# A change to a kernel

A Trainium2 kernel in Tile. Each change is traced through the code before it is run; then its result is given, and at the end why.

## The inputs

From the reference program:

~~~python
D_MODEL = 1024
BATCH = 1
SEQ = 256
DEPTH = 1
CHUNK = 64
N_META = 16
BLOCK = math.gcd(N_META, CHUNK)
N_MIXERS = 2
N_LAYERS_A = (DEPTH + N_MIXERS - 1) // N_MIXERS
N_LAYERS_B = DEPTH // N_MIXERS
EPS = 1e-6
D_FF = 2816
A_HEADS = 8
A_DK = D_MODEL // 2 // A_HEADS
A_DV = D_MODEL // A_HEADS
A_CONV = 4
A_QK = A_HEADS * A_DK
A_V = A_HEADS * A_DV
A_COLS = 2 * A_QK + 2 * A_V + 2 * A_HEADS
B_HEADS = 8
B_DK = 128
B_DV = D_MODEL // B_HEADS
B_F = B_HEADS * B_DK
B_I = B_HEADS * B_DV
B_COLS = 2 * B_F + 2 * B_I
DEPTH_2 = 2
N_A_LAYERS = DEPTH_2 // 2
N_B_LAYERS = DEPTH_2 - N_A_LAYERS
NEG_INF = -1e30
GDN_QK_HEADS = 8
GDN_V_HEADS = 16
GDN_HEAD_DIM = 128
GDN_QK_DIM = GDN_QK_HEADS * GDN_HEAD_DIM
GDN_V_DIM = GDN_V_HEADS * GDN_HEAD_DIM
GDN_CONV_DIM = 2 * GDN_QK_DIM + GDN_V_DIM
GDN_IN_DIM = GDN_CONV_DIM + GDN_V_DIM + 2 * GDN_V_HEADS
GDN_CONV_WIDTH = 4
GDN_CHUNK = 64
SWA_Q_HEADS = 16
SWA_KV_HEADS = 4
SWA_GROUP = SWA_Q_HEADS // SWA_KV_HEADS
SWA_WINDOW = 128
def setup_inputs(seed=0):
    out = dict(first_inputs(seed))
    for name, value in second_inputs(seed + 1).items():
        if name != "x":
            out[name + "_2"] = value
    return out
def setup_inputs(seed=0):
    import zlib
    import numpy as np
    out = dict(_drawn_inputs(seed))
    spreads = {}
    factors = {'a_conv_b': 3.451,
     'a_norm_w_2': 4.205,
     'a_out_norm_w_2': 6.774,
     'kv_norm_w_2': 8.0,
     'b_norm_w_2': 8.0,
     'b_sinks_2': 197.091,
     'ffn_norm_w_2': 4.184,
     'ffn_conv_b_2': 4.063,
     'final_norm_w_2': 22.533,
     'rel_bias_table_2': 3.201}
    for name, (base, spread) in spreads.items():
        noise = np.random.default_rng([zlib.crc32(name.encode()), seed]).standard_normal(out[name].shape)
        drawn = base * np.exp(spread * noise) if base else spread * noise
        out[name] = jnp.asarray(drawn.astype(out[name].dtype))
    for name, factor in factors.items():
        out[name] = (out[name] * factor).astype(out[name].dtype)
    return out
~~~

## The kernel

This version passes the check below. Parts that the changes do not touch are left out, as marked.

~~~python
import math
from contextlib import ExitStack, contextmanager
import numpy as np
import concourse.bass as bass
import concourse.tile as tile
from concourse import mybir
from concourse._compat import with_exitstack
F32 = mybir.dt.float32
F32R = mybir.dt.float32r
I32 = mybir.dt.int32
AF = mybir.ActivationFunctionType
ALU = mybir.AluOpType
AX = mybir.AxisListType
PSUM = bass.MemoryType.PSUM
DRAM = bass.MemoryType.DRAM
D = 1024
KD = 8
NM = 16
SEQ = 256
TT = NM + SEQ
KF = 22
EPS = 1e-6
NEG = -1e30
G_COL = 0
AC_W = 96
AC_B = AC_W + 32
GC_W = AC_B + 8
FC_W = GC_W + 128
FC_B = FC_W + 2 * 132
# ... lines 30 to 36 stand in the diff
K_TRI = 128
K_ML = 256
NKC = 512
class Weave:
    def __init__(self, pe, dve):
        self.pe, self.fill_dve = pe, dve
        self.now = self.dve = self.block = self.pool = 0.0
        self.done, self.fillers, self.chains, self.active, self.delayed = set(), [], [], [], []
        self.free = [0.0] * 8
    def mark(self, *name):
        self.done.add(name)
    def work(self, d, after=0.0):
        self.dve = max(self.dve, self.now + after) + d
        return self.dve
    def later(self, gen, t):
        self.delayed.append([t, gen])
    def gate(self, depth):
        while self.now < self.free[-depth]:
            yield self.free[-depth]
    def step(self):
        while self.fillers:
            try:
                r = next(self.fillers[0])
            except StopIteration:
                self.fillers.pop(0)
                return True
            self.block = 1e9
            if r is None:
                self.now += self.pe
                self.work(self.fill_dve)
                return True
            if isinstance(r, float):
                self.block = r
            return False
        self.block = 1e9
        return False
    def advance(self, c, pool):
        try:
            cost, lat, d = next(c[1])
            self.now += cost
            c[0] = (self.work(d) if d else self.now) + lat
        except StopIteration:
            pool.remove(c)
    def need(self, name):
        while name not in self.done:
            ready = [c for c in self.delayed if c[0] <= self.now]
            if ready:
                self.advance(ready[0], self.delayed)
            elif not self.step():
                self.now = min([c[0] for c in self.delayed] + [self.block])
    def run(self, conc):
        while self.chains or self.active or self.delayed or self.fillers:
            for c in list(self.chains):
                if len(self.active) < conc and all(d in self.done for d in c[0]):
                    self.active.append([self.now, c[1]])
                    self.chains.remove(c)
            pick = None
            for pool in (self.delayed, self.active):
                for c in pool:
                    if pick is None and c[0] <= self.now:
                        pick = (c, pool)
            if pick is not None:
                self.advance(*pick)
            elif not self.step():
                self.now = min([c[0] for c in self.delayed + self.active] + [self.block])
@with_exitstack
def stack_kernel(ctx, tc, w, xt, cols, rows, gw, baw, rel, kc, kb, out):
    nc = tc.nc
    V, S, P_, T_ = nc.vector, nc.scalar, nc.gpsimd, nc.tensor
    const = ctx.enter_context(tc.tile_pool(name="const", bufs=1))
    wraw = ctx.enter_context(tc.tile_pool(name="wraw", bufs=4))
    wspl = ctx.enter_context(tc.tile_pool(name="wspl", bufs=5))
# ... lines 109 to 120 left out
    def after(first, then):
        tc.add_manual_dep(then.ins, first.ins.name,
                          mybir.DependencyInfo(mybir.DependencyClass.NoSync, mybir.DependencyReason.DATA),
                          reason="order")
    lastw, lastmm = [None], [None]
# ... lines 126 to 130 left out
    def load_half(u, raw=None):
        if raw is None:
            raw = whole.get(u)
            if raw is None:
                raw = wraw.tile([128, 1024], F32, name="raw", tag="raw")
            lastw[0] = nc.sync.dma_start(out=raw, in_=w[u // 2, :, (u % 2) * 1024:(u % 2) * 1024 + 1024])
# ... lines 137 to 140 left out
        hi = pool.tile([128, 1024], F32R, name="whi", tag="whi")
        lo = pool.tile([128, 1024], F32R, name="wlo", tag="wlo")
        for c in ((0, 512), (512, 1024)):
            S.copy(hi[:, c[0]:c[1]], raw[:, c[0]:c[1]])
# ... lines 145 to 149 left out
    def more_weights(first, tiles):
        with tc.tile_pool(name="wx", bufs=3) as pool:
            state["extra"], state["end"] = pool, (first + tiles) // 8
            yield
# ... lines 154 to 163 left out
    def wtile(base, i):
        t = base + i
        hf = t // 8
        u = hf
# ... lines 168 to 171 left out
        ahead(hf, u)
        hi, lo, _ = state["half"][hf]
# ... lines 174 to 182 left out
    raw0 = wraw.tile([128, 1024], F32, name="raw", tag="raw")
# ... lines 184 to 189 left out
        raws.append(wraw.tile([128, 1024], F32, name="raw", tag="raw"))
# ... lines 191 to 202 left out
    S.activation(out=dm0, in_=epsc[:, 0:1], func=AF.Silu)
# ... lines 204 to 245 left out
        V.tensor_scalar(out=t.bitcast(I32), in0=v.bitcast(I32), scalar1=1, scalar2=None,
                        op0=ALU.logical_shift_right)
        V.tensor_scalar(out=y.bitcast(I32), in0=t.bitcast(I32), scalar1=-1, scalar2=0x5f3759df,
                        op0=ALU.mult, op1=ALU.add)
# ... lines 250 to 255 left out
    def warm(ps, n, dep=None):
        for _ in range(n):
            ins = T_.matmul(ps[:, 0:128], ones, ones, start=True, stop=True)
            if dep is not None:
                after(dep, ins)
    class Norm:
# ... lines 262 to 266 left out
        def add(self, src, warm=True):
            a = self.acc[:, :self.T]
            if self.pe is not None:
                sq = wk.tile([128, TT], F32, name="sq", tag="sq", bufs=3)
                S.activation(out=sq[:, :self.T], in_=src, func=AF.Square)
# ... lines 272 to 275 left out
            elif self.n == 0:
                S.activation(out=a, in_=src, func=AF.Square)
            else:
                sq = wk.tile([128, TT], F32, name="sq", tag="sq", bufs=3)
                S.activation(out=sq[:, :self.T], in_=src, func=AF.Square)
# ... lines 281 to 288 left out
        def finish(self, half=False, act=True, fill=(0, 0)):
# ... lines 290 to 296 left out
            if pa is None:
                pa = ps_ax()
                for src in (self.acc, self.last):
                    for i, o in enumerate(offs):
                        ins = T_.matmul(pa[:, i:i + 1], src[:, o:o + 128], ones[:, 0:1],
                                        start=src is self.acc and i == 0, stop=src is self.last and i == n - 1)
                if fill[0]:
                    warm(pw, fill[0], ins)
# ... lines 305 to 314 left out
            for i, o in enumerate(offs):
                wd = NM if (T == TT and i == 0) else 128
                ins = T_.transpose(pb[:, o:o + wd], rt[:wd, i:i + 1].to_broadcast([wd, 128]), ident[:wd, :wd])
            if fill[1]:
                warm(pw, fill[1], ins)
            rb = wk.tile([128, TT], F32, name="rb", tag="rb", bufs=2)
            S.copy(rb[:, :T], pb[:, :T])
# ... lines 322 to 325 left out
        S.activation(out=xh[:, k, t0:], in_=hk, func=AF.Identity, scale=gcol(gi, k))
        V.scalar_tensor_tensor(out=xl[:, k, t0:], in0=hk, scalar=gcol(gi, k),
                               in1=xh[:, k, t0:].bitcast(F32), op0=ALU.mult, op1=ALU.subtract)
    def prep_full(k, gi, t0, rb):
# ... lines 330 to 332 left out
        V.scalar_tensor_tensor(out=xn[:, :T], in0=hk, scalar=gcol(gi, k), in1=rb[:, :T],
                               op0=ALU.mult, op1=ALU.mult)
        S.copy(xh[:, k, t0:], xn[:, :T])
        V.tensor_tensor(out=xl[:, k, t0:], in0=xn[:, :T], in1=xh[:, k, t0:].bitcast(F32), op=ALU.subtract)
# ... lines 337 to 341 left out
    def split(dh, dl, src):
        S.copy(dh, src)
        V.tensor_tensor(out=dl, in0=src, in1=dh.bitcast(F32), op=ALU.subtract)
    def down(base, kt, rhs, T, t0, post, fin, group=0, pss=None):
# ... lines 346 to 353 left out
        with tc.tile_pool(name="yg", bufs=1) as yp:
# ... lines 355 to 365 left out
    def ffn(base, T, t0, rb, conv, post, fin, group=4, gi=None):
        with tc.tile_pool(name="hid", bufs=1) as hp, more_weights(base, 66 * KD):
# ... lines 368 to 411 left out
    nc.gpsimd.dma_start(out=rowt, in_=bass.AP(tensor=rows.tensor, offset=rows.offset, ap=[[0, 128], [1, 64]]))
# ... lines 413 to 425 left out
    def lnsig(x, n, pool, dep=None):
        a = pool.tile([128, n], F32, name="lg_a")
        V.scalar_tensor_tensor(out=a, in0=x, scalar=-1.0, in1=x, op0=ALU.mult, op1=ALU.max)
        e = pool.tile([128, n], F32, name="lg_e")
        ins = S.activation(out=e, in_=a, func=AF.Exp, scale=-1.0)
        if dep is not None:
            after(dep, ins)
        V.tensor_scalar(out=a, in0=e, scalar1=2.0, scalar2=None, op0=ALU.add)
        V.reciprocal(a, a)
        y = pool.tile([128, n], F32, name="lg_y")
        V.tensor_tensor(out=y, in0=e, in1=a, op=ALU.mult)
        V.tensor_tensor(out=a, in0=y, in1=y, op=ALU.mult)
        V.tensor_scalar(out=e, in0=a, scalar1=1.0 / 17.0, scalar2=None, op0=ALU.mult)
        for d in (15, 13, 11, 9, 7, 5, 3):
            V.scalar_tensor_tensor(out=e, in0=e, scalar=1.0 / d, in1=a, op0=ALU.add, op1=ALU.mult)
        V.scalar_tensor_tensor(out=e, in0=e, scalar=1.0, in1=y, op0=ALU.add, op1=ALU.mult)
# ... lines 442 to 448 left out
    with tc.tile_pool(name="ml", bufs=1) as mp, tc.tile_pool(name="mw", bufs=2) as mq, more_weights(base, 32 * KD):
# ... lines 450 to 453 left out
        P_.memset(va[:, 0, :, 0:128], 0.0)
        P_.memset(va[:, :, :, 128:130], 1.0)
        wmt = [mp.tile([128, 256], F32, name=f"wm{i}") for i in range(4)]
        for t in wmt:
            P_.memset(t, 0.0)
# ... lines 459 to 474 left out
        def ev_v(m, ps):
# ... lines 476 to 481 left out
            S.copy(va[:, 1:3, m, 0:128], pt[:, 0:256].rearrange("p (a b) -> p a b", a=2))
            S.copy(va[:16, 0, m, 0:128], pt[:16, 256:384])
# ... lines 484 to 496 left out
        V.tensor_tensor(out=gr, in0=psg[:16, :TT], in1=rb[:16, :], op=ALU.mult)
# ... lines 498 to 502 left out
        V.tensor_tensor(out=g_sb, in0=pgt[:, 0:48].rearrange("p (a b) -> p a b", a=3),
                        in1=rowt[:, 0:16].unsqueeze(1).to_broadcast([128, 3, 16]), op=ALU.add)
# ... lines 505 to 509 left out
        V.tensor_scalar(out=fx, in0=fx, scalar1=0.0, scalar2=None, op0=ALU.min)
        V.scalar_tensor_tensor(out=lff, in0=lg, scalar=-2.0, in1=fx, op0=ALU.mult, op1=ALU.add)
# ... lines 512 to 523 left out
        V.scalar_tensor_tensor(out=G_[:16, 0, :], in0=psf[:16, 0:8], scalar=-1.0, in1=g_sb[:16, 0, 0:8],
                               op0=ALU.mult, op1=ALU.add)
        V.scalar_tensor_tensor(out=G_[:, 1:3, :], in0=psf[:, 8:24].rearrange("p (a b) -> p a b", a=2), scalar=-1.0,
                               in1=g_sb[:, 1:3, 0:8], op0=ALU.mult, op1=ALU.add)
# ... lines 528 to 536 left out
        V.tensor_tensor_scan(out=mt, data0=gt, data1=gt, initial=0.0, op0=ALU.max, op1=ALU.max)
# ... lines 538 to 545 left out
        def exp_after(ins):
            after(lastsilu[0], ins)
        def sc(hp):
# ... lines 549 to 551 left out
            for hd, pa in zip(hds, pas):
                for i in range(2):
                    T_.transpose(pa[:, i * 128:i * 128 + 128], M_[:, i, hd:hd + 1].to_broadcast([128, 128]), ident)
# ... lines 555 to 567 left out
                exp_after(S.activation(out=wx, in_=wx, func=AF.Exp, scale=-1.0))
                wm = wmt[hd % 4]
                exp_after(S.activation(out=wm[:16], in_=pa[:16, 0:256], func=AF.Exp, scale=-1.0, bias=G_[:16, 0, hd:hd + 1]))
                V.scalar_tensor_tensor(out=wm[:16], in0=pa[:16, 256:512], scalar=0.125, in1=wm[:16], op0=ALU.mult,
                                       op1=ALU.mult)
                V.scalar_tensor_tensor(out=wx, in0=pq[:, 0:384], scalar=0.125, in1=wx, op0=ALU.mult, op1=ALU.mult)
                wms[hd], wxs[hd] = wm, wx
        def num(hd):
            wm, wx = wms.pop(hd), wxs.pop(hd)
            pn = ps_mm()
            T_.matmul(pn[:, 0:130], wm[:, 0:128], va[:, 0, hd, :], start=True, stop=False)
            T_.matmul(pn[:, 0:130], wx[:, 0:128], va[:, 1, hd, :], start=False, stop=True)
            T_.matmul(pn[:, 256:386], wm[:, 128:256], va[:, 0, hd, :], start=True, stop=False)
            T_.matmul(pn[:, 256:386], wx[:, 128:256], va[:, 1, hd, :], start=False, stop=False)
            T_.matmul(pn[:, 256:386], wx[:, 256:384], va[:, 2, hd, :], start=False, stop=True)
            pnv = pn.rearrange("p (a b) -> p a b", a=2)
            dn = sm.tile([128, 2], F32, name="dn", tag="dn")
            V.tensor_copy(dn, pnv[:, :, 128])
            V.scalar_tensor_tensor(out=dn, in0=dn, scalar=-1.0, in1=dn, op0=ALU.mult, op1=ALU.max)
            V.scalar_tensor_tensor(out=dn, in0=dn, scalar=2.0, in1=em[:, :, hd], op0=ALU.mult, op1=ALU.max)
            V.reciprocal(dn, dn)
            hb = mq.tile([128, 2, 128], F32, name="hb", tag="hb")
            for i in range(2):
                S.activation(out=hb[:, i, :], in_=pnv[:, i, 0:128], func=AF.Copy, scale=dn[:, i:i + 1])
            pns[hd] = hb
        def fin_head(hd):
            hb = pns.pop(hd)
            pt = ps_ax()
            for i in range(2):
                T_.transpose(pt[:, i * 128:i * 128 + 128], hb[:, i, :], ident)
            y = mq.tile([128, 256], F32, name="my", tag="my")
            V.scalar_tensor_tensor(out=y, in0=ogs.pop(hd), scalar=1.0, in1=pt[:, 0:256], op0=ALU.add, op1=ALU.mult)
            split(hh[:, hd, :], hl[:, hd, :], y)
        def ogp(m):
            ps = proj_m(base, ogpos[m], KD, xrhs(NM), SEQ)
            t = wk.tile([128, TT], F32, name="ot", tag="fu0", bufs=3)
            V.tensor_tensor(out=t[:, :SEQ], in0=ps, in1=rb[:, NM:], op=ALU.mult)
            og = mq.tile([128, SEQ], F32, name="og", tag="og", bufs=6)
            S.activation(out=og, in_=t[:, :SEQ], func=AF.Tanh, scale=0.5)
            ogs[m] = og
        for i in range(4):
            kqp(4 + i)
            ogp(i)
        em = mp.tile([128, 2, 8], F32, name="em")
        V.tensor_tensor(out=em, in0=F_, in1=M_, op=ALU.add)
        exp_after(S.activation(out=em, in_=em, func=AF.Exp, scale=-1.0))
        V.tensor_scalar(out=em, in0=em, scalar1=2.0, scalar2=None, op0=ALU.mult)
        sc(0)
        for i in range(8):
            num(i)
            if i % 2 == 0:
                ogp(4 + i // 2)
                if i < 6:
                    sc(i // 2 + 1)
            if i:
                fin_head(i - 1)
        fin_head(7)
        base += 24 * KD
        down(base, 8, lambda k: (hh[:, k, :], hl[:, k, :]), SEQ, NM, (3, False), fin, group=4)
        base += 8 * KD
    _, rb = n2.finish()
# ... lines 629 to 635 stand in the diff
    gx_ = gvp.tile([128, 4096], F32, name="gx", tag="Vn")
    xg = gx_[:, 0:2048].rearrange("p (k t) -> p k t", k=KD)
    u0 = base // 8 + 66
    whole.update({u0: gx_[:, 2048:3072], u0 + 1: gx_[:, 3072:4096], u0 + 2: None, u0 + 3: None})
    def fin(m):
        S.activation(out=xg[:, m, :], in_=h[:, m, NM:], func=AF.Identity, scale=gcol(6, m))
        if m == 0:
            n3.append(Norm(SEQ, True))
        n3[0].add(h[:, m, NM:])
    ffn(base, SEQ, NM, rb, None, (5, True), fin)
    base += 66 * KD
    _, rb = n3[0].finish()
    n4 = Norm(SEQ)
    with tc.tile_pool(name="gd", bufs=1) as gp, tc.tile_pool(name="gw", bufs=2) as gq:
        def unit():
            return gp.tile([128, SEQ], F32, name="u1k", tag="u1k", bufs=55)
        def unit_r():
            return gp.tile([128, SEQ], F32R, name="u1k", tag="u1k", bufs=55)
        Vn = gvp.tile([128, 2, 16, 128], F32, name="Vn", tag="Vn")
        bat = unit()
        nc.gpsimd.dma_start(out=bat, in_=baw.rearrange("p a b -> p (a b)"))
        pss = ps_mm("mm")
        qT, kT = {}, {}
        def conv4(c, ps, scaled=True):
            if not scaled:
                zr = wk.tile([128, TT], F32, name="zr", tag="sq", bufs=3)[:, :SEQ]
                V.tensor_tensor(out=zr, in0=ps, in1=rb[:, :SEQ], op=ALU.mult)
                ps = zr
            wc = lambda tap: colt[:, GC_W + tap * 32 + c:GC_W + tap * 32 + c + 1]
            y = wk.tile([128, TT], F32, name="gy", tag="fu0", bufs=3)[:, :SEQ]
            S.activation(out=y, in_=ps, func=AF.Copy, scale=wc(3))
            for d in (1, 2, 3):
                V.scalar_tensor_tensor(out=y[:, d:], in0=ps[:, :SEQ - d], scalar=wc(3 - d), in1=y[:, d:],
                                       op0=ALU.mult, op1=ALU.add)
            return y
        pos = {km: i for i, km in enumerate(GD_ORDER)}
        fill = Weave(pe=0.32, dve=0.14)
        nfill = [0]
        def ps_fill(late):
            if not late:
                return ps_mm()
            nfill[0] += 1
            return ps_mm("st") if nfill[0] % 3 else ps_ax()
        tanh0 = [None]
        def tanh_silu(dst, y):
            t = wk.tile([128, TT], F32, name="vs", tag="fu1", bufs=2)[:, :SEQ]
            tanh0[0] = S.activation(out=t, in_=y, func=AF.Tanh, scale=0.5)
            V.scalar_tensor_tensor(out=dst, in0=t, scalar=1.0, in1=y, op0=ALU.add, op1=ALU.mult)
        def ev_qk(m, ps):
            y = conv4((m + 8) % 16, ps, m >= 4)
            dst = unit()
            (kT if m < 8 else qT)[m % 8] = dst
            tanh_silu(dst, y)
            t = fill.work(1.2 if m >= 4 else 1.55)
            fill.free.append(t)
            fill.later(sumsq(m, dst), fill.work(0.34, t + 0.6 - fill.now) + 0.3)
        def sumsq(m, src):
            sq = wk.tile([128, TT], F32, name="sq", tag="sq", bufs=3)
            S.activation(out=sq[:, :SEQ], in_=src, func=AF.Square)
            yield 0.0, 1.0, 0.0
            for i in range(2):
                T_.matmul(pss[:, i * 16 + m:i * 16 + m + 1], sq[:, i * 128:i * 128 + 128], ones[:, 0:1],
                          start=True, stop=True)
            fill.mark("q", m)
            yield 0.43, 0.0, 0.0
        def qkp(m):
            late = ("g",) in fill.done
            yield from fill.gate(3)
            ps = ps_fill(late)[:, :SEQ]
            b0 = base + pos["kq"[m // 8], m % 8] * KD
            for k in range(KD):
                mm3(ps, wtile(b0, k), xrhs(NM)(k), k == 0, k == KD - 1)
                yield
            ev_qk(m, ps)
        def vp(m):
            late = ("g",) in fill.done
            yield from fill.gate(3)
            ps = ps_fill(late)[:, :SEQ]
            b0 = base + pos["v", m] * KD
            for k in range(KD):
                mm3(ps, wtile(b0, k), xrhs(NM)(k), k == 0, k == KD - 1)
                yield
# ... lines 718 to 721 left out
            fill.later(vt(m, y), fill.work(0.34, t + 0.6 - fill.now) + 0.3)
        def vt(m, y):
            while ("n",) not in fill.done:
                yield 0.0, 0.5, 0.0
# ... lines 726 to 731 left out
            fill.mark("v", m)
            yield 0.43, 0.0, 0.0
        bar = gp.tile([32, SEQ], F32, name="bar")
        bab = gp.tile([128, 2, 32], F32, name="bab")
# ... lines 736 to 748 left out
        def gates():
            yield 0.0, 0.8, 0.0
# ... lines 751 to 754 left out
            yield 0.2, 0.3, 0.2
            fill.mark("b")
        ssk = gp.tile([128, 2, 8], F32, name="ssk")
        nq2 = gp.tile([128, 2, 8], F32, name="nq2")
        nk = gp.tile([128, 2, 8], F32, name="nk")
        nkh = gp.tile([128, 2, 8], F32, name="nkh")
        rk2 = gp.tile([128, 2, 8], F32, name="rk2")
        ax_ = gp.tile([128, 2, 16], F32, name="ax_")
        ea = gp.tile([128, 16], F32, name="ea")
        gg = gp.tile([128, 2, 16], F32, name="gg")
        bt = gp.tile([128, 2, 16], F32, name="bt")
        cc = gp.tile([128, 2, 16], F32, name="cc")
        cn = gp.tile([128, 2, 16], F32, name="cn")
        gc = gp.tile([128, 2, 16], F32, name="gc")
        gx = gp.tile([128, 16], F32, name="gx")
        def norms():
# ... lines 771 to 773 left out
            rk = rsqrt_dve(sskf, 16, gp)
# ... lines 775 to 777 left out
            fill.mark("n")
            yield 0.0, 0.0, 2.4
        def norms_q():
# ... lines 781 to 783 left out
            yield 0.0, 0.0, 0.1
            fill.mark("nq")
        def gates2():
            V.tensor_tensor(out=ax_, in0=bab[:, :, 16:32],
                            in1=rowt[:, 16:32].unsqueeze(1).to_broadcast([128, 2, 16]), op=ALU.add)
            axf = ax_.rearrange("p a b -> p (a b)")
            lg = lnsig(axf, 32, gp)
            V.tensor_scalar(out=axf, in0=axf, scalar1=0.0, scalar2=None, op0=ALU.max)
            V.scalar_tensor_tensor(out=axf, in0=lg, scalar=2.0, in1=axf, op0=ALU.mult, op1=ALU.add)
            after(tanh0[0], S.activation(out=ea, in_=rowt[:, 32:48], func=AF.Exp))
            V.scalar_tensor_tensor(out=gg, in0=ax_, scalar=-1.0, in1=ea.unsqueeze(1).to_broadcast([128, 2, 16]),
# ... lines 795 to 799 left out
            for i in range(2):
                V.tensor_tensor(out=cc[:, i, :].rearrange("p (a b) -> p a b", b=2),
                                in0=bt[:, i, :].rearrange("p (a b) -> p a b", b=2),
                                in1=rk2[:, i, :].unsqueeze(2).to_broadcast([128, 8, 2]), op=ALU.mult)
            V.tensor_scalar(out=cn, in0=cc, scalar1=-1.0, scalar2=None, op0=ALU.mult)
            yield 0.0, 1.5, 3.6
# ... lines 806 to 810 left out
            V.tensor_tensor(out=gx, in0=pgc[:, 32:48], in1=gc[:, 0, :], op=ALU.subtract)
            yield 0.3, 0.3, 0.2
            fill.mark("g")
        N21, A, zs, hhs, hls = {}, {}, {}, {}, {}
        def urows(g):
            t = ud[g // 16]
            return bass.AP(tensor=t.tensor, offset=t.offset + (g % 16) * UG, ap=[[128, 128], [UG, 2], [1, 128]])
        def zp(m):
            yield from fill.gate(3)
            ps = ps_fill(True)[:, :SEQ]
            b0 = base + pos["z", m] * KD
            for k in range(KD):
                mm3(ps, wtile(b0, k), xrhs(NM)(k), k == 0, k == KD - 1)
                yield
            t = wk.tile([128, TT], F32, name="zt", tag="fu1", bufs=2)[:, :SEQ]
            S.activation(out=t, in_=ps, func=AF.Tanh, scale=0.5)
            z = unit()
            V.scalar_tensor_tensor(out=z, in0=t, scalar=1.0, in1=ps, op0=ALU.add, op1=ALU.mult)
            zs[m] = z
            fill.free.append(fill.work(0.34, 0.7))
            fill.mark("z", m)
        def stage1(q8):
            kt, qt = kT.pop(q8), qT.pop(q8)
            pk = ps_mm("mm")
            T_.matmul(pk[:, 0:256], kt[:, 0:128], kt, start=True, stop=True)
            T_.matmul(pk[:, 256:384], kt[:, 128:256], kt[:, 128:256], start=True, stop=True)
            pq = ps_mm("mm")
            T_.matmul(pq[:, 0:256], kt[:, 0:128], qt, start=True, stop=True)
            T_.matmul(pq[:, 256:384], kt[:, 128:256], qt[:, 128:256], start=True, stop=True)
            pqm = gq.tile([128, 2, 128], F32, name="pqm", tag="pqm", bufs=1)
            V.tensor_tensor(out=pqm, in0=pq[:, 0:384].rearrange("p (a b) -> p a b", a=3)[:, 0:3:2, :],
                            in1=tri.unsqueeze(1).to_broadcast([128, 2, 128]), op=ALU.mult)
            U, A[q8], N21[q8] = [unit(), unit()], [unit(), unit(), unit()], unit()
            pgs = ps_mm("mm")
            for j in range(2):
                vh = 2 * q8 + j
                pg = pgs[:, j * 256:j * 256 + 256]
                for i in range(2):
                    T_.transpose(pg[:, i * 128:i * 128 + 128], gc[:, i, vh:vh + 1].to_broadcast([128, 128]), ident)
                dc = gq.tile([128, 384], F32, name="dc", tag="dc", bufs=2)
                for i in range(2):
                    S.activation(out=dc[:, i * 256:i * 256 + 128], in_=pg[:, i * 128:i * 128 + 128], func=AF.Relu,
                                 scale=-1.0, bias=gc[:, i, vh:vh + 1])
                S.activation(out=dc[:, 128:256], in_=pg[:, 128:256], func=AF.Exp, bias=gx[:, vh:vh + 1])
                dv = dc.rearrange("p (a b) -> p a b", a=3)[:, 0:3:2, :]
                S.activation(out=dv, in_=dv, func=AF.Exp, scale=-1.0)
                for i in range(2):
                    V.scalar_tensor_tensor(out=U[j][:, i * 128:i * 128 + 128], in0=pk[:, i * 256:i * 256 + 128],
                                           scalar=cn[:, i, vh:vh + 1], in1=dc[:, i * 256:i * 256 + 128],
                                           op0=ALU.mult, op1=ALU.mult)
                t = fill.work(0.8)
                fill.later(ustore(q8, j, U[j]), t + 0.5)
                V.tensor_tensor(out=N21[q8][:, j * 128:j * 128 + 128], in0=pk[:, 128:256], in1=dc[:, 128:256],
                                op=ALU.mult)
                V.tensor_tensor(out=A[q8][2][:, j * 128:j * 128 + 128], in0=pq[:, 128:256], in1=dc[:, 128:256],
                                op=ALU.mult)
                V.tensor_tensor(out=A[q8][j].rearrange("p (a b) -> p a b", a=2), in0=pqm, in1=dv, op=ALU.mult)
                fill.work(1.1)
                yield 0.86, 0.3, 0.0
        stored = [0]
        def ustore(q8, j, u):
# ... lines 872 to 878 stand in the diff
                while ("q", 8 + q8) not in fill.done:
# ... lines 880 to 939 stand in the diff
            r32 = unit()[:, 0:128].rearrange("p (g n) -> p g n", g=4)
            pr = ps_mm("mm")
            for b in (0, 64):
                for g in range(4):
                    ins = T_.matmul(pr[b + 32:b + 64, g * 32:g * 32 + 32], us(g, b, 32, b + 32, 32), X[b:b + 32, g, b:b + 32],
                                    start=True, stop=True)
# ... lines 946 to 952 stand in the diff
                for g in range(4):
                    T_.matmul(px[b:b + 32, g * 32:g * 32 + 32], r32[b + 32:b + 64, g, :],
                              Y[b + 32:b + 64, g, b + 32:b + 64], start=True, stop=True)
                for g in range(4 if b == 0 else 0):
                    T_.matmul(px[b + 32:b + 64, g * 32:g * 32 + 32], Y[b + 32:b + 64, g, b + 32:b + 64],
                              r32[b + 32:b + 64, g, :], start=True, stop=True)
# ... lines 959 to 971 stand in the diff
                T_.matmul(px[0:64, g * 64:g * 64 + 64], r64[64:128, g, :], Y[64:128, g, 64:128], start=True, stop=True)
            V.tensor_copy(Y[0:64, :, 64:128], px[0:64, 0:256].rearrange("p (g n) -> p g n", g=4))
            yield 0.43, 0.4, 0.3
            yield from solve(q8, Y)
        def solve(q8, Y):
            n21 = N21.pop(q8)
            pcs = [unit(), unit()]
            pc = [pcs[g // 2][:, (g % 2) * 128:(g % 2) * 128 + 128] for g in range(4)]
            fill.need(("v", 2 * q8))
            fill.need(("v", 2 * q8 + 1))
            pw = ps_mm("mm")
            for j in range(2):
                vh = 2 * q8 + j
                T_.matmul(pw[:, j * 128:j * 128 + 128], Y[:, 2 * j], Vn[:, 0, vh, :], start=True, stop=True)
                S.activation(out=pc[2 * j], in_=pw[:, j * 128:j * 128 + 128], func=AF.Copy,
                             scale=cc[:, 0, vh:vh + 1])
            yield 0.43, 1.0, 0.0
            pw2 = ps_mm("mm")
            for j in range(2):
                T_.matmul(pw2[:, j * 128:j * 128 + 128], n21[:, j * 128:j * 128 + 128], pc[2 * j],
                          start=True, stop=True)
            V.tensor_tensor(out=Vn[:, 1, 2 * q8:2 * q8 + 2, :], in0=Vn[:, 1, 2 * q8:2 * q8 + 2, :],
                            in1=pw2[:, 0:256].rearrange("p (a b) -> p a b", a=2), op=ALU.subtract)
            yield 0.43, 0.4, 0.34
            pw3 = ps_mm("mm")
            for j in range(2):
                vh = 2 * q8 + j
                T_.matmul(pw3[:, j * 128:j * 128 + 128], Y[:, 2 * j + 1], Vn[:, 1, vh, :], start=True, stop=True)
                S.activation(out=pc[2 * j + 1], in_=pw3[:, j * 128:j * 128 + 128], func=AF.Copy,
                             scale=cc[:, 1, vh:vh + 1])
            yield 0.43, 1.0, 0.0
            yield from outp(q8, pc)
        def outp(q8, pc):
            aa = A.pop(q8)
            po = ps_mm("mm")
            ss = sm.tile([128, 4], F32, name="ss", tag="ss")
            for j in range(2):
                o0 = j * 256
                T_.matmul(po[:, o0:o0 + 128], aa[j][:, 0:128], pc[2 * j], start=True, stop=True)
                T_.matmul(po[:, o0 + 128:o0 + 256], aa[2][:, j * 128:j * 128 + 128], pc[2 * j], start=True, stop=False)
                T_.matmul(po[:, o0 + 128:o0 + 256], aa[j][:, 128:256], pc[2 * j + 1],
                          start=False, stop=True)
            obs = [unit(), unit()]
            ob = [obs[g // 2][:, (g % 2) * 128:(g % 2) * 128 + 128] for g in range(4)]
            for g in range(4):
                S.activation(out=ob[g], in_=po[:, g * 128:g * 128 + 128], func=AF.Square,
                             accum_out=ss[:, g:g + 1])
            rv = sm.tile([128, 4], F32, name="rv", tag="rv")
            V.scalar_tensor_tensor(out=rv.rearrange("p (j i) -> p j i", j=2),
                                   in0=ss.rearrange("p (j i) -> p j i", j=2), scalar=4.0 / 128.0,
                                   in1=nq2[:, :, q8].unsqueeze(1).to_broadcast([128, 2, 2]),
                                   op0=ALU.mult, op1=ALU.add)
            ro = rsqrt_dve(rv, 4, sm)
            for g in range(4):
                S.activation(out=ob[g], in_=po[:, g * 128:g * 128 + 128], func=AF.Copy, scale=ro[:, g:g + 1])
            yield 1.28, 2.7, 1.2
            pt = ps_mm("mm")
            for g in range(4):
                T_.transpose(pt[:, g * 128:g * 128 + 128], ob[g], ident)
            for j in range(2):
                vh = 2 * q8 + j
                fill.need(("z", vh))
                y = gq.tile([128, 256], F32, name="gyo", tag="gyo", bufs=1)
                V.scalar_tensor_tensor(out=y, in0=pt[:, j * 256:j * 256 + 256], scalar=colt[:, WO_C:WO_C + 1],
                                       in1=zs.pop(vh), op0=ALU.mult, op1=ALU.mult)
                hhs[vh], hls[vh] = unit_r(), unit_r()
                split(hhs[vh], hls[vh], y)
            yield 0.85, 0.8, 1.5
            fill.mark("h", q8)
        base_o = base + 48 * KD
        def op_all():
            while any(("v", m) not in fill.done for m in range(16)):
                yield ("v",)
            acc = [ps_mm("st"), ps_mm("st"), ps_ax(), ps_ax()]
            pss = [acc[j // 2][:, (j % 2) * SEQ:(j % 2) * SEQ + SEQ] for j in range(KD)]
            for k in range(16):
                while ("h", k // 2) not in fill.done:
                    yield ("h", k // 2)
                for j in range(KD):
                    mm3(pss[j], wtile(base_o, KD * k + j), (hhs[k], hls[k]), k == 0 and j % 2 == 0, k == 15 and j % 2 == 1)
                    yield
            for j in range(KD):
                ev_o(j, pss[j])
        def ev_o(m, ps):
            V.tensor_tensor(out=h[:, m, NM:], in0=ps, in1=h[:, m, NM:], op=ALU.add)
            prep(m, 9, NM)
            n4.add(h[:, m, NM:])
        first()
        gen = {"k": qkp, "q": lambda m: qkp(8 + m), "v": vp, "z": zp}
        fill.fillers = [gen[kind](m) for kind, m in GD_ORDER[4:]] + [op_all()]
        fill.chains = [([("q", 4)], gates()), ([("q", m) for m in range(8)], norms()),
                       ([("q", m) for m in range(8, 16)], norms_q()), ([("n",), ("b",)], gates2()),
                       ([("g",)], front(0)), ([("s", 0)], invert(0)), ([("f", 0)], front(1)),
# ... lines 1065 to 1071 stand in the diff
        base += 64 * KD
    gv.close()
    _, rb = n4.finish()
    n5 = Norm(SEQ)
    def fin(m):
        prep(m, 7, NM)
        n5.add(h[:, m, NM:])
    bctx = ctx.enter_context(ExitStack())
    bp = bctx.enter_context(tc.tile_pool(name="bias", bufs=1))
    relt = bp.tile([32, 16], F32, name="relt")
    kbt = bp.tile([33, 384], F32, name="kbt")
    msk = bp.tile([16, 384], F32, name="msk")
    bv = bp.tile([16, 384], F32, name="bv")
    Tb = bp.tile([128, 16, 256], F32, name="Tb")
    bvd = gdr.tile([16, 16, 384], F32, name="bvd")
    def bias_in():
        nc.gpsimd.dma_start(out=relt, in_=rel)
        nc.gpsimd.dma_start(out=kbt, in_=kb)
        nc.gpsimd.dma_start(out=msk, in_=bass.AP(tensor=kb.tensor, offset=kb.offset + 32 * 384, ap=[[0, 16], [1, 384]]))
    def bias_rows():
        pb = ps_ax()
        T_.matmul(pb[:16, 0:384], relt, kbt[:32, :], start=True, stop=True)
        V.tensor_tensor(out=bv, in0=pb[:16, 0:384], in1=msk, op=ALU.add)
        nc.gpsimd.dma_start(out=bvd.rearrange("q h x -> h q x"), in_=bv.unsqueeze(1).to_broadcast([16, 16, 384]))
    pace = bp.tile([128, 16], F32, name="pace")
    def bias_tile(a):
        P_.tensor_copy(pace[:, a:a + 1], newest[0].bitcast(F32))
        nc.gpsimd.dma_start(out=Tb[8 * a:8 * a + 8], in_=bass.AP(
            tensor=bvd.tensor, offset=bvd.offset + (a % 2) * 8 * (16 * 384 - 1) + 127 - 16 * (a // 2), ap=[[16 * 384 - 1, 8], [384, 16], [1, 256]]))
    background[:] = [bias_in, lambda: None, bias_rows, lambda: None]
    for a in range(16):
        background += [lambda a=a: bias_tile(a)]
    ffn(base, SEQ, NM, rb, 0, None, fin, gi=9)
    base += 66 * KD
    rt, rb = n5.finish()
    n6 = Norm(SEQ)
    def fin(m):
        prep(m, 10, NM)
        n6.add(h[:, m, NM:])
    with more_weights(base, 20 * KD), tc.tile_pool(name="at", bufs=1) as ap_, tc.tile_pool(name="aw", bufs=2) as aq:
        kk = ap_.tile([128, 2, SEQ], F32, name="kk")
        vt = ap_.tile([128, 2, 256], F32, name="vt")
        hh = ap_.tile([128, 8, SEQ], F32R, name="ahh")
        hl = ap_.tile([128, 8, SEQ], F32R, name="ahl")
        def ev_kv(m, ps):
            if m < 2:
                V.tensor_tensor(out=kk[:, m, :], in0=ps, in1=rb[:, :SEQ], op=ALU.mult)
            else:
                t = wk.tile([128, TT], F32, name="vtt", tag="fu0", bufs=3)[:, :SEQ]
                S.copy(t, ps)
                pt = ps_ax()
                for i in range(2):
                    T_.transpose(pt[:, i * 128:i * 128 + 128], t[:, i * 128:i * 128 + 128], ident)
                for i in range(2):
                    S.activation(out=vt[:, i, (m - 2) * 128:(m - 2) * 128 + 128], in_=pt[:, i * 128:i * 128 + 128],
                                 func=AF.Copy, scale=rt[:, i:i + 1])
        proj(base, 4, KD, xrhs(NM), SEQ, ev_kv, group=4)
        base += 4 * KD
        for k in range(KD):
            prep(k, 8, NM)
        qts, pts = {}, {}
# ... lines 1133 to 1137 left out
        def hq_of(m, hf):
            return (m if m < 4 else m + 4) + 4 * hf
        def sco(m):
# ... lines 1141 to 1144 left out
            for c0, c1, i, n in ((0, 128, 0, 128), (128, 384, 1, 256)):
                for hf in range(2):
                    pr = slice(64 * hf, 64 * hf + 64)
                    T_.matmul(pq[hf][:, c0:c1], qt[pr, 128 * i:128 * i + 128], kk[pr, (h0 + 4 * hf) // 8, 0:n],
                              start=True, stop=True)
            for hf in range(2):
                hq, ps_ = h0 + 4 * hf, pq[hf]
# ... lines 1152 to 1156 left out
                V.reduce_max(out=mx[:, hf, 0:1], in_=s[:, 0:128], axis=AX.X)
                V.reduce_max(out=mx[:, hf, 1:2], in_=s[:, 128:384], axis=AX.X)
# ... lines 1159 to 1162 left out
            for hf in range(2):
                hq = h0 + 4 * hf
                sk = rowt[:, 48 + hq:49 + hq]
                s = ss[hf]
                V.tensor_scalar(out=nm[:, hf, :], in0=mx[:, hf, :], scalar1=sk, scalar2=-1.0,
                                op0=ALU.max, op1=ALU.mult)
                S.activation(out=s[:, 0:128], in_=s[:, 0:128], func=AF.Exp, bias=nm[:, hf, 0:1],
                             accum_out=dn[:, hf, 0:1])
                S.activation(out=s[:, 128:384], in_=s[:, 128:384], func=AF.Exp, bias=nm[:, hf, 1:2],
                             accum_out=dn[:, hf, 1:2])
                S.activation(out=es[:, hf, :], in_=nm[:, hf, :], func=AF.Exp, bias=sk)
# ... lines 1174 to 1176 left out
        def pv(m):
            ss, dn = pts.pop(m)
            pTs = []
            for hf in range(2):
                pt = ps_ax()
                for i in range(3):
                    T_.transpose(pt[:, i * 128:i * 128 + 128], ss[hf][:, i * 128:i * 128 + 128], ident)
                pT = aq.tile([128, 384], F32, name="pT", tag="pT", bufs=3)
                S.copy(pT, pt[:, 0:384])
                pTs.append(pT)
            po = ps_mm("mm" if m >= 6 else None)
            for hf in range(2):
                kv = hq_of(m, hf) // 4
                v0 = vt[:, 0, kv * 64:kv * 64 + 64]
                v1 = vt[:, 1, kv * 64:kv * 64 + 64]
                pT = pTs[hf]
                o0 = hf * 64
# ... lines 1194 to 1196 left out
            on = aq.tile([128, 256], F32, name="on", tag="on", bufs=2)
            V.tensor_tensor(out=on.rearrange("p (n f d) -> p n f d", n=2, f=2),
                            in0=po[:, 0:256].rearrange("p (n f d) -> p n f d", n=2, f=2),
                            in1=dn.rearrange("p f n -> p n f").unsqueeze(3).to_broadcast([128, 2, 2, 64]),
                            op=ALU.mult)
            px = ps_ax()
            for i in range(2):
                T_.transpose(px[:, i * 128:i * 128 + 128], on[:, i * 128:i * 128 + 128], ident)
            S.copy(hh[:, m, :], px[:, 0:256])
            V.tensor_tensor(out=hl[:, m, :], in0=px[:, 0:256], in1=hh[:, m, :].bitcast(F32), op=ALU.subtract)
# ... lines 1207 to 1227 left out
    with tc.tile_pool(name="fo", bufs=1) as fp:
# ... lines 1229 to 1232 left out
        for k in (0, 1, 2, 3, 6, 7):
            V.scalar_tensor_tensor(out=o[k // 2][:, k % 2, :], in0=h[:, k, NM:], scalar=gcol(11, k), in1=n7.pb[:, :SEQ],
                                   op0=ALU.mult, op1=ALU.mult)
            if k < 2:
                P_.tensor_tensor(out=o[2][:, k, :], in0=o[2][:, k, :], in1=rb[:, :SEQ], op=ALU.mult)
# ... lines 1238 to 1320 left out
~~~

## The check

Each version is built for the chip and then run in the instruction-level simulator with its race detector on. The run must end, and the outputs must be finite and agree with the reference within bounds. A version can fail by a data race, a semaphore race, a deadlock, NaN or inf, wrong values, a read of memory that it has not written, or a refusal by the build. The simulator fills memory that was never written with NaN and refuses most reads of bytes that still belong to an earlier tile. Tile gives a tile its slot at its first write; tiles of one tag take their slots in the order in which the code first writes them, while other ready work may be reordered; a deadlock over slots is found when the kernel is built.

## Change 1, to the kernel above

~~~diff
--- before.py
+++ after.py
@@ -30,7 +30,7 @@
 WO_C = FC_B + 88
 NCOL = WO_C + 1
 LOOK = 3
-INVERT_COST = 55.0
+INVERT_COST = 34.0
 GD_ORDER = [(kind, m) for kind, a, b in (("k", 0, 8), ("q", 0, 4), ("z", 0, 8), ("q", 4, 8), ("z", 8, 16), ("v", 0, 16))
             for m in range(a, b)]
 K_ID = 0
@@ -629,7 +629,7 @@
     gdr = ctx.enter_context(tc.tile_pool(name="gdr", bufs=1, space=DRAM))
     UG = 4 * 129 * 32
     ud = [gdr.tile([16, UG], F32, name=f"ud{i}") for i in range(2)]
-    xyd = [gdr.tile([64, 32, 64], F32, name=f"xyd{i}") for i in range(2)]
+    xyd = [gdr.tile([2, 64, 2, 512], F32, name=f"xyd{i}") for i in range(2)]
     n3 = []
     gv = ctx.enter_context(ExitStack())
     gvp = gv.enter_context(tc.tile_pool(name="gv", bufs=1))
@@ -872,7 +872,11 @@
             (nc.gpsimd if q8 < 4 else nc.scalar).dma_start(out=urows(4 * q8 + 2 * j), in_=u)
             stored[0] += 1
             if stored[0] % 8 == 0:
-                fill.mark("s", stored[0] // 8 - 1)
+                hf = stored[0] // 8 - 1
+                yield 0.0, 4.0, 0.0
+                bload(2 * hf)
+                bload(2 * hf + 1)
+                fill.mark("s", hf)
             yield 0.0, 0.0, 0.0
         def front(hf):
             for q8 in range(4 * hf, 4 * hf + 4):
@@ -880,60 +884,71 @@
                     yield 0.0, 0.5, 0.0
                 yield from stage1(q8)
             fill.mark("f", hf)
-        B = gp.tile([128, 32, 32], F32, name="B", tag="B")
-        Z = gp.tile([128, 32, 32, 2], F32, name="Z", tag="Z")
-        P_.memset(Z, 0.0)
-        P_.memset(Z.rearrange("p a b t -> p (a b t)")[:, 0:2048:66], 1.0)
-        tmp = gp.tile([128, 256], F32, name="tmp")
+        Bs = [gp.tile([128, 32, 32], F32, name=f"B{i}", tag=f"B{i}") for i in range(2)]
+        Zs = [gp.tile([128, 1024], F32, name=f"Z{i}", tag=f"Z{i}") for i in range(2)]
+        for z in Zs:
+            P_.memset(z, 0.0)
+            for par in range(2):
+                P_.memset(z[64 * par:64 * par + 64, 16 * par:512:33], 1.0)
+        tmp = gp.tile([128, 144], F32, name="tmp")
         lastinv = [None]
-        xyt = [gp.tile([128, 4, 256], F32, name=f"XY{i}") for i in range(3)]
+        xyt = [gp.tile([128, 2, 4, 128], F32, name=f"XY{i}") for i in range(2)]
         for t in xyt:
             P_.memset(t, 0.0)
+        def bload(q):
+            for par in range(2):
+                p0 = 64 * par + 32 * (q % 2)
+                (nc.gpsimd if q < 2 and par == 0 else nc.scalar).dma_start(out=Bs[q // 2][p0:p0 + 32], in_=bass.AP(
+                    tensor=ud[q // 2].tensor, offset=ud[q // 2].offset + 32 * (q % 2) * 129 * 32,
+                    ap=[[129 * 32, 32], [128, 32], [1, 32]]))
         def invert(hf):
-            p0 = 64 * hf
-            pr = slice(p0, p0 + 64)
-            X, Y = Z[pr, :, :, 0], Z[pr, :, :, 1]
-            nc.gpsimd.dma_start(out=B[pr], in_=bass.AP(tensor=ud[hf].tensor, offset=ud[hf].offset,
-                                                     ap=[[129 * 32, 64], [128, 32], [1, 32]]))
+            B, z = Bs[hf], Zs[hf]
+            X = z[:, 0:512].rearrange("p (i c) -> p i c", c=16)
+            Y = z[:, 512:1024].rearrange("p (c i) -> p c i", c=16)
             first = None
             for i in range(31):
-                n = 31 - i
-                t = tmp[pr, 0:n * (i + 1)].rearrange("p (r j) -> p r j", r=n)
-                ins = P_.tensor_tensor(out=t, in0=X[:, i, 0:i + 1].unsqueeze(1).to_broadcast([64, n, i + 1]),
-                                 in1=B[pr, i, i + 1:32].unsqueeze(2).to_broadcast([64, n, i + 1]), op=ALU.mult)
+                n, w = 31 - i, i // 2 + 1
+                t = tmp[:, 0:n * w].rearrange("p (r j) -> p r j", r=n)
+                ins = P_.tensor_tensor(out=t, in0=X[:, i, 0:w].unsqueeze(1).to_broadcast([128, n, w]),
+                                 in1=B[:, i, i + 1:32].unsqueeze(2).to_broadcast([128, n, w]), op=ALU.mult)
                 if first is None and lastinv[0] is not None:
                     after(lastinv[0], ins)
                 first = ins
-                P_.tensor_tensor(out=X[:, i + 1:32, 0:i + 1], in0=X[:, i + 1:32, 0:i + 1], in1=t, op=ALU.add)
-            lastinv[0] = P_.tensor_copy(Y, X.rearrange("p i j -> p j i"))
-            nc.gpsimd.dma_start(out=xyd[hf], in_=Z[pr].rearrange("p a b t -> p a (b t)"))
-            fill.pool = max(fill.pool, fill.now + 6.0) + INVERT_COST
-            yield 0.0, fill.pool + 6.0 - fill.now, 0.0
+                P_.tensor_tensor(out=X[:, i + 1:32, 0:w], in0=X[:, i + 1:32, 0:w], in1=t, op=ALU.add)
+            lastinv[0] = P_.tensor_copy(Y, X.rearrange("p i c -> p c i"))
+            for par in range(2):
+                nc.gpsimd.dma_start(out=xyd[hf][par], in_=z[64 * par:64 * par + 64].rearrange("p (t e) -> p t e", t=2))
+            fill.pool = max(fill.pool, fill.now + 8.0) + INVERT_COST
+            yield 0.0, fill.pool + (15.0, 9.0)[hf] - fill.now, 0.0
             fill.mark("i", hf)
         turn = [0.0]
         def levels(q8):
+            t = max(fill.now, turn[0])
+            turn[0] = t + 5.0
+            yield 0.0, t - fill.now, 0.0
             u = [unit(), unit()]
             for j in range(2):
                 nc.sync.dma_start(out=u[j], in_=urows(4 * q8 + 2 * j))
-            t = max(fill.now, turn[0])
-            turn[0] = t + 5.0
-            yield 0.0, t - fill.now, 0.0
-            if q8 < 6:
-                XY = xyt[q8 % 3]
-            elif q8 == 6:
-                XY = gp.tile([128, 4, 256], F32, name="XY", tag="B")
-                P_.memset(XY, 0.0)
+            if q8 in (0, 1, 6, 7):
+                XY = xyt[q8 % 2]
             else:
-                XY = gp.tile([128, 2048], F32, name="XY", tag="Z")[:, 0:1024].rearrange("p (g c) -> p g c", g=4)
-                P_.memset(XY, 0.0)
+                XY = gp.tile([128, 2, 4, 128], F32, name="XY", tag=("B0", "Z0", "B1", "Z1")[q8 - 2])
+                (V if q8 < 4 else P_).memset(XY, 0.0)
             src = xyd[q8 // 4]
+            def part(par, a, t, ap):
+                return bass.AP(tensor=src.tensor, offset=src.offset + (par * 64 + 16 * (q8 % 4) + a) * 1024 + t * 512, ap=ap)
             for a in range(4):
-                ins = nc.sync.dma_start(out=XY[32 * a:32 * a + 32, :, 64 * a:64 * a + 64], in_=bass.AP(
-                    tensor=src.tensor, offset=src.offset + (16 * (q8 % 4) + a) * 2048,
-                    ap=[[64, 32], [4 * 2048, 4], [1, 64]]))
-                after(lastw[0], ins)
-            xyv = XY.rearrange("p g (c t) -> p g c t", t=2)
-            X, Y = xyv[:, :, :, 0], xyv[:, :, :, 1]
+                r0 = 32 * a
+                for par in range(2):
+                    c0 = r0 + 16 * par
+                    if a < 3:
+                        ins = nc.sync.dma_start(out=XY[r0:r0 + 32, 0, :, c0:c0 + 16],
+                                                in_=part(par, a, 0, [[16, 32], [4 * 1024, 4], [1, 16]]))
+                        after(lastw[0], ins)
+                    ins = nc.sync.dma_start(out=XY[r0 + par:r0 + 32:2, 1, :, r0:r0 + 32],
+                                            in_=part(par, a, 1, [[32, 16], [4 * 1024, 4], [1, 32]]))
+                    after(lastw[0], ins)
+            X, Y = XY[:, 0], XY[:, 1]
             yield 0.0, 3.0, 0.0
             def us(g, r0, nr, c0, ncl):
                 return u[g // 2][r0:r0 + nr, (g % 2) * 128 + c0:(g % 2) * 128 + c0 + ncl]
@@ -946,7 +961,8 @@
                     if b == 0 and g == 0:
                         after(lastmm[0], ins)
             for b in (32, 96):
-                S.copy(r32[b:b + 32], pr[b:b + 32, 0:128].rearrange("p (g n) -> p g n", g=4))
+                S.copy(r32[b:b + 32].rearrange("p g (c t) -> p g c t", t=2),
+                       pr[b:b + 32, 0:128].rearrange("p (g t c) -> p g c t", g=4, t=2))
             yield 0.5, 0.9, 0.0
             px = ps_mm("mm")
             for b in (0, 64):
@@ -959,13 +975,15 @@
             for b in (0, 64):
                 V.tensor_copy(Y[b:b + 32, :, b + 32:b + 64], px[b:b + 32, 0:128].rearrange("p (g n) -> p g n", g=4))
                 if b == 0:
-                    V.tensor_copy(X[32:64, :, 0:32], px[32:64, 0:128].rearrange("p (g n) -> p g n", g=4))
+                    V.tensor_copy(X[32:64, :, 0:32].rearrange("p g (t c) -> p g c t", t=2),
+                                  px[32:64, 0:128].rearrange("p (g c t) -> p g c t", g=4, t=2))
             yield 1.0, 0.4, 0.8
             r64 = unit().rearrange("p (g n) -> p g n", g=4)
             pr = ps_mm("mm")
             for g in range(4):
                 T_.matmul(pr[64:128, g * 64:g * 64 + 64], us(g, 0, 64, 64, 64), X[0:64, g, 0:64], start=True, stop=True)
-            S.copy(r64[64:128], pr[64:128, 0:256].rearrange("p (g n) -> p g n", g=4))
+            S.copy(r64[64:128].rearrange("p g (b c t) -> p (g b) c t", b=2, t=2),
+                   pr[64:128, 0:256].rearrange("p (g b t c) -> p (g b) c t", g=4, b=2, t=2))
             yield 0.43, 0.7, 0.0
             px = ps_mm("mm")
             for g in range(4):
@@ -1065,7 +1083,7 @@
                        ([("s", 1), ("s", 0)], invert(1))]
         for q8 in range(8):
             cond = [("i", q8 // 4)]
-            if 3 <= q8 < 6:
+            if q8 >= 6:
                 cond.append(("h", q8 - 3))
             fill.chains.append((cond, levels(q8)))
         fill.run(6)
~~~

### Trace

**Step 1. Inventory.**
- `INVERT_COST` goes 55 to 34. It feeds only the Weave clock.
- `xyd` becomes `[2, 64, 2, 512]`: parity, matrix, X or Y, 512 values.
- `ustore` yields 4.0, then issues `bload(2 * hf)` and `bload(2 * hf + 1)` before marking `("s", hf)`.
- `B` and `Z` become `Bs[2]` and `Zs[2]`, tags B0, B1, Z0, Z1. `tmp` has 144 columns and `xyt` has two tiles.
- `invert` runs on 128 partitions, with the columns of one matrix split by parity over the two partition halves.
- `levels` waits for its turn before `unit()`, picks tiles anew and loads by parity.
- Three evacuations (r32, X, r64) permute columns.
- The `("h", q8 - 3)` condition now applies to q8 of 6 and 7.

**Step 2. Does bload fill every B partition with the right matrix?** A row g of `ud` has UG = 16512 = 4 * 4128 elements. Diagonal block a starts at 32a * 129 = 4128a, so matrix m = 4g + a starts at 4128m. For hf=0, q=0 writes partitions 0-31 and 64-95 from matrices 0-31, and q=1 writes 32-63 and 96-127 from offset 32 * 4128. For hf=1, q=2 and q=3 do the same on `Bs[1]` and `ud[1]`. Partition 64*par + m holds matrix m. The last element is 63*4128 + 31*128 + 31 = 264063, below 16 * 16512 = 264192. All 128 partitions are written.

**Step 3. Can bload be traced before the eighth store?** `stored[0]` reaches 8 after that `dma_start`, `hf` is taken before the yield, and the loads follow. The reads are therefore traced after the stores and Tile records the DRAM read-after-write. `invert(hf)` needs `("s", hf)`, marked after the loads. The scalar queue may stall on the stores, but they do not depend on it in return: u was computed by earlier instructions.

**Step 4. Identity.** Element (i, j=2c+par) sits at 16i + c = 33c + 16par. For par=0 the slice `0:512:33` gives 0..495, 16 elements. For par=1 it gives 16..511, again 16. These are exactly the diagonals, over a zeroed tile.

**Step 5. Does the narrower w lose or add terms?** At i=0, w=1: par 0 has column 0, par 1 has column 1 whose row-0 value is 0, so it adds zero. At i=15, w=8: par 0 reaches column 14 and par 1 column 15, all nonzero columns. At i=30, n=1, w=16: every column, column 31 being zero there. The size n*w peaks at i=14 with 17*8 = 136, and i=16 gives 135. Both fit in 144. Operands are all SBUF on GpSimd starting at partition 0, and each Q7 core reads only its own partitions.

**Step 6. Transposed copy and store.** `Y[c, i] = X[i, c]`, at 512 + 32c + i, disjoint from X. The store sends `z[64*par...]` as [64, 2, 512] into `xyd[hf][par]` of the same shape. Matrix m of parity par starts at (64par + m) * 1024.

**Step 7. Load into XY.** `part` gives (par*64 + 16*(q8%4) + a)*1024 + 512t; the g step of 4*1024 is four matrices. For X, rows step 16 and 16 values land in columns r0 + 16par + c: [32, 4, 16] on both sides. For Y, 16 rows step 32 and land in partitions r0 + par + 2c: for a=3, par=1 they are 97, 99, ..., 127, sixteen of them. Is a two-partition step legal? It lies in dim 0; the Trainium skill's DMA page warns against partition steps in later dims, and its dim-0 one-row limit is stated for compute engines. The destination avoids the warned form.

**Step 8. X of block 3 is not loaded. Is it read?** r32 reads `X[b:b+32, g, b:b+32]` for b = 0 and 64, blocks 0 and 2. r64 reads `X[0:64, g, 0:64]`, blocks 0 and 1. Block 3 is never read.

**Step 9. Column orders.** In `pr`, columns come as 16t + c. The r32 copy puts them at 2c + t, natural. `px[32:64]` is natural, and its copy into X puts column 2c+t at 16t+c, matching the loaded blocks. r64 reads `(g b t c)` and writes `32b + 2c + t`. Here g stride 64 equals b count 2 times 32, so `(g b)` merges into one step of 32. Y and both r operands are natural for the next products. Each access has partition plus three free dims, with fp32 into SBUF. Values agree.

**Step 10. Tile reuse.** q8=2..5 take B0, Z0, B1, Z1, each 1024 fp32 like the first occupants. q8=2 and 3 wait for `("i", 0)`, by when the last accesses of `Bs[0]` and `Zs[0]` are traced. q8=4 and 5 wait for `("i", 1)`. No old accessor comes after the new first write, so the release cannot cycle. All four are memset before the loads.

**Step 11. xyt reuse by 6 and 7.** q8=6 rewrites `xyt[0]`, used by q8=0, after only `("h", 3)`. Could levels(0) still have untraced reads? Turns are 5.0 apart, `run` picks the earlier active chain first, and a `need` inside one chain advances no other active chain. Chain 3 starts 15 units behind on the same steps, so chain 0 finishes first. The same holds for 7 against 1 with `("h", 4)`. Stale contents: every nonzero region that is read is rewritten, and `X[0:32, 32:64]` and lower Y were never made nonzero.

**Step 12. Slots of u1k, 55.** With all fronts done, A and N21 hold 32 and zs up to 16, so 48. A levels chain adds 2 (u), then up to 4 with r32 and r64, then about 2 for pcs, and ends at minus 2. Earlier the u pair was taken before the turn wait; now it comes after, which lowers the count. Lifting the h condition lets chain 3 start without h0, but at spacing 5.0. Three overlapping chains give about 48+2+3+2 = 55. Is there a burst in which a long `need(("v", ...))` lets chains 1-3 all take u? By the printed costs a v pair takes about 5.1, near the turn spacing, and inversion ends around the time z finishes, so a large burst looks unlikely. The exact clock includes omitted lines, so this stays a residual risk.

**Step 13. Space.** Before: B 4096, Z 8192, tmp 1024, xyt 12288, sum 25600. After: 8192, 8192, 576, 8192, sum 25152. It shrinks.

**Step 14. Manual edges.** `after(lastinv[0], ins)` and `after(lastw[0], ins)` point from already traced instructions to new ones, so by themselves they close no cycle.

**Step 15. Weighing.** The layout algebra closes throughout. The riskiest new access is the rewrite of `xyt[0]` by levels(6), closed by `cond.append(("h", q8 - 3))` together with the in-order turns. The main remaining danger is a slot deadlock in u1k if the Weave order bursts, which the numbers do not favour. The forecast is a pass.

Verdict before the run: it passes the check (chance of passing: 83 in 100).

### Result

The version passed the check. It also gave the right result on a Trainium2 chip.

## Why change 1 passed

A near version deadlocked:

~~~text
DeadlockException: Deadlock detected!
Tile u1k_9101 (needed by I-9103, InstDMACopy from kernel.py::928) is waiting for a slot of tag 'u1k' (without tag= or offset=, a tile's tag is its name) of pool 'gd' (bufs=55); all of that tag's slots are held by u1k_7411, u1k_7457, u1k_7497, u1k_7520, u1k_7521, u1k_7522, u1k_7523, u1k_7565, u1k_7566, u1k_7567, u1k_7568, u1k_7611, u1k_7612, u1k_7613, u1k_7614, u1k_7657, u1k_7658, u1k_7659, u1k_7660, u1k_7692, u1k_7729, u1k_7767, u1k_7805, u1k_7910, u1k_8031, u1k_8032, u1k_8033, u1k_8034, u1k_8107, u1k_8108, u1k_8109, u1k_8110, u1k_8208, u1k_8209, u1k_8210, u1k_8211, u1k_8243, u1k_8279, u1k_832 [cut]
[cut]
~~~

From that version to this one:

~~~diff
--- before.py
+++ after.py
@@ -31,5 +31,5 @@
 NCOL = WO_C + 1
 LOOK = 3
-INVERT_COST = 51.0
+INVERT_COST = 34.0
 GD_ORDER = [(kind, m) for kind, a, b in (("k", 0, 8), ("q", 0, 4), ("z", 0, 8), ("q", 4, 8), ("z", 8, 16), ("v", 0, 16))
             for m in range(a, b)]
@@ -924,10 +924,10 @@
         turn = [0.0]
         def levels(q8):
+            t = max(fill.now, turn[0])
+            turn[0] = t + 5.0
+            yield 0.0, t - fill.now, 0.0
             u = [unit(), unit()]
             for j in range(2):
                 nc.sync.dma_start(out=u[j], in_=urows(4 * q8 + 2 * j))
-            t = max(fill.now, turn[0])
-            turn[0] = t + 5.0
-            yield 0.0, t - fill.now, 0.0
             if q8 in (0, 1, 6, 7):
                 XY = xyt[q8 % 2]
~~~

The place where this could most easily break is the 55-slot `u1k` tag. With both fronts done, `A` and `N21` hold 8 × 4 = 32 tiles, and `zs` holds up to 16, which makes 48.

When `("i", 0)` is marked, chains 0 to 3 all become runnable, since only `if q8 >= 6:` adds a condition and `fill.run(6)` admits six. In the near version each chain ran `u = [unit(), unit()]` and its loads before the turn yield. Four chains then want 8 tiles, and 48 + 8 = 56 exceeds 55. The slots return only when later steps of those chains have finished, and those steps first write further `u1k` tiles, which take their slots behind the waiting one, so Tile finds a deadlock.

The message fits: an `InstDMACopy` needs a tile of `u1k`, and all 55 slots are held. By the header of the second hunk, line 928 of the near version is `nc.sync.dma_start(out=u[j], in_=urows(4 * q8 + 2 * j))`, so the waiting tile is one of a `u` pair. The list of holders is cut, so the split into 48 long-lived tiles and 7 of `u` is inferred from the code.

In this version `yield 0.0, t - fill.now, 0.0` comes first, with turns 5.0 apart, so a chain takes its pair only on its turn. `INVERT_COST` also fell from 51.0 to 34.0, which moves the chains against the z fillers. Which of the two edits suffices alone is not run. The slot rule comes from the stated check and the message; the counts come from the code.

The trace in hindsight. Step 12 decided it. It counted 32 + 16 = 48, saw that the pair "was taken before the turn wait; now it comes after, which lowers the count", and asked about a burst of chains taking `u`.

It did not add up the old order, 48 + 8 = 56, which would have shown why the move matters. Its three-chain total of 55 and its "a large burst looks unlikely" were estimates over the Weave clock, part of which is left out.

The pass settles the slot doubt of step 12 for this build, and the values in steps 7 to 9. The chip run also gave the right result.

To carry over. When trace order comes from a cost model and tiles share a nearly full tag, count the tiles that every chain released by one mark takes before its first pacing yield, on top of the long-lived ones.
